# A change to a kernel

A Trainium2 kernel in Tile for eight cores. Each change is traced through the code before it is run; then its result is given, and at the end why.

## The inputs

From the reference program:

~~~python
D_MODEL = 2048
BATCH = 1
SEQ = 1024
DEPTH = 1
D_MIX = D_MODEL
CONV_K = 4
S5_WIDTH = D_MIX // 4
S5_GROUP = 16
S5_NGROUPS = S5_WIDTH // S5_GROUP
S5_STATE = 64
S5_DT_MIN = 1e-3
S5_DT_MAX = 1e-1
ML_HEADS = 4
ML_DV = 192
ML_DQK = ML_DV // 2
ML_WIDTH = ML_HEADS * ML_DV
ML_QK_DIM = ML_HEADS * ML_DQK
ML_CHUNK = 64
SSD_WIDTH = D_MIX - S5_WIDTH - ML_WIDTH
SSD_HEADDIM = 64
SSD_HEADS = SSD_WIDTH // SSD_HEADDIM
SSD_GROUPS = 4
SSD_RATIO = SSD_HEADS // SSD_GROUPS
SSD_STATE = 128
SSD_CHUNK = 128
SSD_CONV_DIM = SSD_WIDTH + 2 * SSD_GROUPS * SSD_STATE
SSD_DT_MIN = 1e-3
SSD_DT_MAX = 1e-1
IN_SIZES = (S5_WIDTH, S5_WIDTH,
            2 * ML_QK_DIM, ML_WIDTH,
            ML_HEADS, ML_HEADS, ML_WIDTH,
            ML_WIDTH,
            SSD_CONV_DIM, SSD_HEADS, SSD_WIDTH)
N_IN = sum(IN_SIZES)
DEEPNORM_ALPHA = (2.0 * DEPTH) ** 0.25
DEEPNORM_BETA = (8.0 * DEPTH) ** -0.25
EPS = 1e-5
kernel_name = 'hybrid_s5_mlstm_ssd_parallel_heads'
~~~

The reference program's inputs, by name, type and shape, before any split over the cores:

~~~text
x: bfloat16 [1, 1024, 2048]
w_in: bfloat16 [1, 2048, 6676]
w_out: bfloat16 [1, 2048, 2048]
ln_g: bfloat16 [1, 2048]
ln_b: bfloat16 [1, 2048]
s5_lambda_re: bfloat16 [1, 32, 64]
s5_lambda_im: bfloat16 [1, 32, 64]
s5_log_step: bfloat16 [1, 32]
s5_b_re: bfloat16 [1, 32, 64, 16]
s5_b_im: bfloat16 [1, 32, 64, 16]
s5_c_re: bfloat16 [1, 32, 16, 64]
s5_c_im: bfloat16 [1, 32, 16, 64]
s5_d: bfloat16 [1, 512]
s5_w_glu: bfloat16 [1, 512, 512]
s5_b_glu: bfloat16 [1, 512]
ml_conv_w: bfloat16 [1, 4, 768]
ml_conv_b: bfloat16 [1, 768]
ml_i_bias: bfloat16 [1, 4]
ml_f_bias: bfloat16 [1, 4]
ml_norm_g: bfloat16 [1, 768]
ssd_conv_w: bfloat16 [1, 4, 1792]
ssd_conv_b: bfloat16 [1, 1792]
ssd_dt_bias: bfloat16 [1, 12]
ssd_a_log: bfloat16 [1, 12]
ssd_d: bfloat16 [1, 12]
ssd_norm_g: bfloat16 [1, 768]
~~~

## The kernel

This version passes the check below. Parts that the changes do not touch are left out, as marked.

~~~python
import numpy as np
import concourse.bass as bass
from concourse import mybir
from concourse.libnrt import (PhysicalAddress, get_dma_mask_from_physical, logical_to_physical_core_id)
from concourse.kernels.custom_comms.subchip_allgather import plan as pair_plan
from concourse.kernels.custom_comms.operand import DstId, remote_transfer
A = mybir.ActivationFunctionType
OP = mybir.AluOpType
BF = mybir.dt.bfloat16
F32 = mybir.dt.float32
RG = [list(range(8))]
D = 2048
T = 1024
ALPHA = 2.0 ** 0.25
EPS = 1e-5
C_U, C_ZS5, C_Q, C_K, C_V = 0, 512, 1024, 1408, 1792
C_I, C_F, C_O, C_Z = 2560, 2564, 2568, 3336
C_X, C_B, C_C, C_DT, C_ZS = 4104, 4872, 5384, 5896, 5908
HT = 512
NH = 2
BIG = 1.0e30
MAGIC = 12582912.0
TWO_PI = 6.283185
def input_shard_spec():
    return {}
def kernel(tc, ins, outs):
# ... lines 27 to 29 left out
    half = pid % 2
    V, S, P, G, SY = nc.vector, nc.scalar, nc.tensor, nc.gpsimd, nc.sync
    ds = bass.ds
# ... lines 33 to 44 left out
    with ExitStack() as es:
        es.enter_context(nc.allow_non_contiguous_dma(reason="parameter columns"))
        es.enter_context(nc.allow_low_precision(reason="bf16 activations"))
        cp = es.enter_context(tc.tile_pool(name="cp", bufs=1))
        ep_cm = tc.tile_pool(name="ep", bufs=1, side="right")
        ep = ep_cm.__enter__()
        st = ep
        dr = es.enter_context(tc.tile_pool(name="dr", bufs=2, space=bass.MemoryType.DRAM))
        psA = es.enter_context(tc.tile_pool(name="psA", bufs=3, space=bass.MemoryType.PSUM))
        psS = es.enter_context(tc.tile_pool(name="psS", bufs=1, space=bass.MemoryType.PSUM))
        psB = es.enter_context(tc.tile_pool(name="psB", bufs=4, space=bass.MemoryType.PSUM))
        def bank(dt=F32, n=512):
            return psB.tile([128, n], dt, name="pb", tag="pb")
        xt = [cp.tile([128, 8, T], BF, name="xt%d" % i) for i in range(2)]
        def xk(k, a, b):
            return xt[k // 8][:, k % 8, a:b]
        cst = cp.tile([128, 512], F32, name="cst")
        S.dma_start(out=cst[:], in_=cdram[:])
        wBC = ep.tile([128, 16, 128], BF, name="wBC")
        wQK = ep.tile([128, 16, 96], BF, name="wQK")
        wX = ep.tile([128, 16, 103], BF, name="wX")
        wU = ep.tile([128, 16, 128], BF, name="wU")
        wT = cp.tile([128, 16, 384], BF, name="wT")
        def wload(eng, t, o, n, col, k0=0, k1=16):
            eng.dma_start(out=t[:, k0:k1, o:o + n], in_=wr[:, k0:k1, ds(col, n)])
        def xload(eng, k):
            eng.dma_start_transpose(out=xt[k // 8][:, k % 8:k % 8 + 1, :], in_=x[:, k * 128:(k + 1) * 128])
# ... lines 72 to 88 left out
        NI = 17
        iot = st.tile([128, NI], F32, name="iot")
        G.iota(iot[:, 0:8], pattern=[[-1, 8]], base=7, channel_multiplier=0, allow_small_or_imprecise_dtypes=True)
        G.iota(iot[:, 8:17], pattern=[[1, 9]], base=0, channel_multiplier=0, allow_small_or_imprecise_dtypes=True)
        iok = st.tile([128, 129], F32, name="iok")
        G.iota(iok[:], pattern=[[1, 129]], base=0, channel_multiplier=0, allow_small_or_imprecise_dtypes=True)
        identf, trif, negm, onesf = cst[:, 0:128], cst[:, 128:256], cst[:, 256:384], cst[:, 384:512]
        identb = cp.tile([128, 128], BF, name="identb")
        V.tensor_copy(out=identb[:], in_=identf)
        NPAR = 64
        pbs, pars = [], []
        for i in range(4):
            pbi = st.tile([128, NPAR], BF, name="pb16%d" % i)
            V.memset(pbi[:], 0.0)
            pbs.append(pbi)
            pars.append(cp.tile([128, NPAR], F32, name="par%d" % i))
        def sect(c):
            return 0 if c < 25 else (1 if c < 34 else (2 if c < 40 else 3))
        def cload(p0, n, col, ap, eng=None):
            (eng or G).dma_start(out=pbs[sect(col)][p0:p0 + n, col:col + ap.shape[-1]], in_=ap)
        def conv_load(p0, n, col, wname, bname, c0):
            cload(p0, n, col, ins[wname][0][:, ds(c0, n)].rearrange("k c -> c k"))
        PLR, PLI, PST, PSD, PBG, PGM, PGS = 34, 36, 38, 40, 44, 48, 54
# ... lines 112 to 119 left out
        sB = st.tile([128, 2, 2, 16], BF, name="sB")
        for ri, nm in ((0, "s5_b_re"), (1, "s5_b_im")):
            G.dma_start(out=sB[:, ri], in_=ins[nm][0][ds(pid * 4, 4)].rearrange("(a g) p c -> (g p) a c", a=2))
        sC = st.tile([64, 2, 2, 64], BF, name="sC")
# ... lines 124 to 127 left out
        PQ, PK, PX, PB, PC = 0, 5, 10, 15, 20
        convb = {"Q": [(0, 96, "ml_conv_b", half * 384 + head * 96)],
                 "X": [(0, 64, "ssd_conv_b", ssd_main), (64, 96, "ssd_conv_b", ssd_shr)]}
        browB = ep.tile([1, 128], BF, name="browB")
        G.dma_start(out=browB[:], in_=ins["ssd_conv_b"][:, ds(half * 512 + head * 128 + 768, 128)])
        browQ = {}
        for nm, n in (("Q", 96), ("X", 96)):
            dg = ep.tile([128, 4, n], BF, name="dg" + nm)
# ... lines 136 to 142 left out
        conv_load(64, 32, PX, "ssd_conv_w", "ssd_conv_b", ssd_shr)
        def bload(col, ap):
            n = ap.shape[-1]
            G.dma_start(out=pbs[sect(col)][:, col:col + n], in_=ap.partition_broadcast(128))
        PI, PA, PD, PS = 25, 29, 31, 33
# ... lines 148 to 158 left out
        def pc(c, n=1, p=128):
            return pars[sect(c)][0:p, c:c + n]
        V.tensor_copy(out=pars[2][:], in_=pbs[2][:])
        V.tensor_scalar(out=pars[0][:, 0:25], in0=pbs[0][:, 0:25], scalar1=0.5, scalar2=None, op0=OP.mult)
        step = st.tile([128, 2], F32, name="step")
        S.activation(out=step[:], in_=pc(PST, 2), func=A.Exp)
        sre = st.tile([128, 2], F32, name="sre")
        V.tensor_mul(out=sre[:], in0=pc(PLR, 2), in1=step[:])
        sim = st.tile([128, 2], F32, name="sim")
        V.tensor_mul(out=sim[:], in0=pc(PLI, 2), in1=step[:])
        def frac(out, in_, off=0.0):
            t = st.tile(list(in_.shape), F32, name="frt", tag="frt%d" % (in_.free_size()))
            if off:
                V.tensor_scalar(out=out, in0=in_, scalar1=off, scalar2=None, op0=OP.add)
                in_ = out
            V.tensor_scalar(out=t[:], in0=in_, scalar1=MAGIC, scalar2=MAGIC, op0=OP.add, op1=OP.subtract)
            V.tensor_tensor(out=out, in0=in_, in1=t[:], op=OP.subtract)
        turn = st.tile([128, 2], F32, name="turn")
        V.tensor_scalar(out=turn[:], in0=sim[:], scalar1=float(1.0 / (2 * np.pi)), scalar2=None, op0=OP.mult)
        frac(turn[:], turn[:])
        ang = st.tile([128, 2, NI], F32, name="ang")
        V.tensor_tensor(out=ang[:], in0=iot[:].unsqueeze(1).to_broadcast([128, 2, NI]),
                        in1=turn[:].unsqueeze(2).to_broadcast([128, 2, NI]), op=OP.mult)
        frac(ang[:], ang[:])
        mag = st.tile([128, 2, NI], F32, name="mag")
        V.tensor_tensor(out=mag[:], in0=iot[:].unsqueeze(1).to_broadcast([128, 2, NI]),
                        in1=sre[:].unsqueeze(2).to_broadcast([128, 2, NI]), op=OP.mult)
        S.activation(out=mag[:], in_=mag[:], func=A.Exp)
        r8 = cp.tile([128, 2], F32, name="r8")
        S.activation(out=r8[:], in_=sre[:], func=A.Exp, scale=8.0)
        t8 = st.tile([128, 2], F32, name="t8")
        V.tensor_scalar(out=t8[:], in0=turn[:], scalar1=8.0, scalar2=None, op0=OP.mult)
        frac(t8[:], t8[:])
        angk = st.tile([128, 2, 129], F32, name="angk")
        V.tensor_tensor(out=angk[:], in0=iok[:].unsqueeze(1).to_broadcast([128, 2, 129]),
                        in1=t8[:].unsqueeze(2).to_broadcast([128, 2, 129]), op=OP.mult)
        frac(angk[:], angk[:])
        angc = st.tile([128, 2, NI], F32, name="angc")
        frac(angc[:], ang[:], 0.25)
        angkc = st.tile([128, 2, 129], F32, name="angkc")
        frac(angkc[:], angk[:], 0.25)
        pw = st.tile([128, 2, 2, NI], F32, name="pw")
        S.activation(out=pw[:, 0], in_=angc[:], func=A.Sin, scale=TWO_PI)
        S.activation(out=pw[:, 1], in_=ang[:], func=A.Sin, scale=TWO_PI)
        cosk = cp.tile([128, 2, 129], F32, name="cosk")
        S.activation(out=cosk[:], in_=angkc[:], func=A.Sin, scale=TWO_PI)
        sink = cp.tile([128, 2, 3, 129], F32, name="sink")
        last_sin = S.activation(out=sink[:, :, 0], in_=angk[:], func=A.Sin, scale=TWO_PI)
        V.tensor_scalar(out=sink[:, :, 1], in0=sink[:, :, 0], scalar1=-1.0, scalar2=None, op0=OP.mult)
# ... lines 208 to 210 left out
        q1 = st.tile([128, 8, 2], F32, name="q1")
        lr, li = pc(PLR, 2), pc(PLI, 2)
        V.tensor_scalar(out=q1[:, 0], in0=pw[:, 0, :, 9], scalar1=-1.0, scalar2=None, op0=OP.add)
        lbi = pw[:, 1, :, 9]
        V.tensor_mul(out=q1[:, 1], in0=lr, in1=lr)
        V.tensor_mul(out=q1[:, 2], in0=li, in1=li)
        V.tensor_add(out=q1[:, 1], in0=q1[:, 1], in1=q1[:, 2])
        V.reciprocal(out=q1[:, 1], in_=q1[:, 1])
        V.tensor_mul(out=q1[:, 2], in0=q1[:, 0], in1=lr)
        V.tensor_mul(out=q1[:, 3], in0=lbi, in1=li)
        V.tensor_add(out=q1[:, 2], in0=q1[:, 2], in1=q1[:, 3])
        V.tensor_mul(out=q1[:, 2], in0=q1[:, 2], in1=q1[:, 1])
        V.tensor_mul(out=q1[:, 3], in0=lbi, in1=lr)
        V.tensor_mul(out=q1[:, 4], in0=q1[:, 0], in1=li)
        V.tensor_sub(out=q1[:, 3], in0=q1[:, 3], in1=q1[:, 4])
        V.tensor_mul(out=q1[:, 3], in0=q1[:, 3], in1=q1[:, 1])
        qr = q1[:, 2].unsqueeze(2).to_broadcast([128, 2, 16])
        qi = q1[:, 3].unsqueeze(2).to_broadcast([128, 2, 16])
        bb = st.tile([128, 2, 2, 16], F32, name="bb")
        bt = st.tile([128, 2, 16], F32, name="bt")
        V.tensor_mul(out=bb[:, 0], in0=sB[:, 0], in1=qr)
        V.tensor_mul(out=bt[:], in0=sB[:, 1], in1=qi)
        V.tensor_sub(out=bb[:, 0], in0=bb[:, 0], in1=bt[:])
        bt2 = st.tile([128, 2, 16], F32, name="bt2")
        V.tensor_mul(out=bb[:, 1], in0=sB[:, 0], in1=qi)
        V.tensor_mul(out=bt2[:], in0=sB[:, 1], in1=qr)
        V.tensor_add(out=bb[:, 1], in0=bb[:, 1], in1=bt2[:])
        cT = st.tile([128, 2, 2, 16], F32, name="cT")
# ... lines 239 to 245 left out
        Bp = st.tile([128, 2, 2, 240], BF, name="Bp")
        V.memset(Bp[:], 0.0)
        CPz = st.tile([128, 2, 2, 256], BF, name="CPz")
# ... lines 249 to 251 left out
        VT = st.tile([128, 2, 2, 128], BF, name="VT")
        ta = st.tile([128, 9, 16], F32, name="ta")
        tb = st.tile([128, 9, 16], F32, name="tb")
        for pr in range(2):
            def pwb(ri, lo, n):
                return pw[:, ri, pr, lo:lo + n].unsqueeze(2).to_broadcast([128, n, 16])
            def mb(t, ri, n):
                return t[:, ri, pr].unsqueeze(1).to_broadcast([128, n, 16])
# ... lines 260 to 273 left out
        CPO = cp.tile([128, 2, 4, 128], BF, name="CPO")
# ... lines 275 to 278 left out
        Vs = cp.tile([128, 2, 2, 128], BF, name="Vs")
# ... lines 280 to 284 left out
        Tg = cp.tile([128, 4, 128], BF, name="Tg")
        hd = st.tile([128, 4], F32, name="hd")
        V.tensor_scalar(out=hd[:], in0=pbs[3][:, PSD:PSD + 4], scalar1=0.5, scalar2=None, op0=OP.mult)
# ... lines 288 to 297 left out
        Mext = cp.tile([128, 1 + T], F32, name="Mext")
        V.memset(Mext[:, 0:1], 0.0)
        Fc = cp.tile([128, 9], F32, name="Fc")
        V.memset(Fc[:, 0:1], 0.0)
        zcol = cp.tile([128, 1], F32, name="zcol")
        V.memset(zcol[:], 0.0)
        wO = cp.tile([128, 16, 1024], BF, name="wO")
        wG = cp.tile([128, 4, 512], BF, name="wG")
        wor = ins["w_out"][0].rearrange("(k p) n -> p k n", p=128)
        def proj_ch(wt, m, h, pool=None):
            ps = psA.tile([128, HT], F32, name="pa", tag="pa") if pool is None else pool.tile([128, HT], F32, name="s5p", tag="s5p")
            for k in range(16):
                P.matmul(out=ps[0:m, :], lhsT=wt[:, k, 0:m], rhs=xk(k, h * HT, (h + 1) * HT),
                         start=(k == 0), stop=(k == 15))
            return ps
        def pair_gather(cx, i, dst, src):
            for arm in tc.SwitchCoreId([mybir.EngineType.Pool], n=128):
                me = pair_plan(2, 0)[arm.pa.phys]
                trs = []
                for w in me.writes:
                    pa = PhysicalAddress.from_phys(w.dst)
                    trs.append(remote_transfer(dst_ids=[DstId(rid=pa.rid, pnc=pa.pnc)], dma_engine_mask=w.engines,
                                               remote_sem=cx.sems[i].sem, src=src[:], dst=dst[:, me.rank]))
                cx.remote_dma_fused(trs)
            cx.wait_inc(cx.sems[i], 16, acquire=[dst[:]])
        cin, dgs = {}, {}
        onesb = ep.tile([1, HT], BF, name="onesb")
        V.memset(onesb[:], 1.0)
        V.tensor_scalar(out=browB[:], in0=browB[:], scalar1=0.5, scalar2=None, op0=OP.mult)
        for nm, n, pcol in (("B", 128, PB), ("Q", 96, PQ), ("X", 96, PX)):
            kk_ = n if n == 128 else n + 1
            t = ep.tile([128, 3 + T], BF, name="cin" + nm)
            V.memset(t[:, 0:3], 0.0)
            dg = browQ[nm] if n < 128 else ep.tile([128, 4, n], BF, name="dg" + nm)
# ... lines 332 to 338 left out
        def conv_silu(nm, ps, pcol, h, out):
            t, n, kk_ = cin[nm]
            o = h * HT
            with tc.issue_after(last_sin.ins):
                S.activation(out=t[0:n, 3 + o:3 + o + HT], in_=ps[0:n, :], func=A.Copy)
            pcv = bank()
            for kk in range(4):
                ke = kk_ if kk == 3 else n
                P.matmul(out=pcv[0:n, :], lhsT=dgs[nm][0:ke, kk], rhs=t[0:ke, o + kk:o + kk + HT], start=(kk == 0),
                         stop=(kk == 3 and n < 128))
            if n == 128:
                P.matmul(out=pcv[:], lhsT=browB[:], rhs=onesb[:], start=False, stop=True)
            th = ep.tile([128, HT], BF, name="th", tag="th", bufs=2)
            S.activation(out=th[0:n, :], in_=pcv[0:n, :], func=A.Tanh)
            V.scalar_tensor_tensor(out=out, in0=th[0:n, :], scalar=1.0, in1=pcv[0:n, :], op0=OP.add, op1=OP.mult)
        pr2 = [cp.tile([128, 2, T], BF, name="pr2%d" % h) for h in range(2)]
        xs_ = []
        for h in range(NH):
            xsnd = ep.tile([128, T], BF, name="xsnd%d" % h)
# ... lines 358 to 363 left out
        with tc.collective(replica_groups=RG, shared_outs=[pr2[0][:], pr2[1][:]], sems=3) as cx:
            passed = cx.remote_sem_update_broadcast(cx.sems[2]).ins
            for h in range(NH):
                if h:
                    conv_silu("B", psb[h], PB, h, xs_[h][:, 0:HT])
                conv_silu("Q", psq[h], PQ, h, xs_[h][0:96, HT:T])
                pair_gather(cx, h, pr2[h], xs_[h])
            cx.wait_inc(cx.sems[2], passed.remote_sem_inc(), acquire_for_writing=[pr2[0][:]])
        G.tensor_copy(out=wG[0:1, 0, 0:1], in_=pr2[1][0:1, 0, 0:1])
        SY.dma_start(out=wG[:], in_=ins["s5_w_glu"][0].rearrange("(k p) n -> p k n", p=128))
        for kk in range(8):
            G.tensor_copy(out=wO[0:1, 2 * kk, 0:1], in_=pr2[1][0:1, 0, 0:1])
            SY.dma_start(out=wO[:, 2 * kk:2 * kk + 2], in_=wor[:, 2 * kk:2 * kk + 2, ds(half * 1024, 1024)])
        Bc = [pr2[h][:, 0, 0:HT] for h in range(2)]
        Cc = [pr2[h][:, 1, 0:HT] for h in range(2)]
        qc = [pr2[h][0:96, 0, HT:T] for h in range(2)]
        kc = [pr2[h][0:96, 1, HT:T] for h in range(2)]
        xc = cp.tile([128, T], BF, name="xc")
        gt = cp.tile([128, 8, 4], F32, name="gt")
        for h in range(NH):
            psx = proj_ch(wX, 103, h)
            grow = ep.tile([7, HT], F32, name="grow", tag="y2")
            S.activation(out=grow[:], in_=psx[96:103, :], func=A.Copy)
            conv_silu("X", psx, PX, h, xc[0:96, h * HT:(h + 1) * HT])
            pgt = bank(F32, 28)
            for c in range(4):
                P.transpose(out=pgt[:, 7 * c:7 * c + 7], in_=grow[:, c * 128:(c + 1) * 128], identity=identf[0:7, 0:7])
            pgv = pgt[:].rearrange("p (c g) -> p c g", c=4)
            gts = gt[:, 4 * h:4 * h + 4]
            V.tensor_copy(out=gts[:, :, 0:1], in_=pgv[:, :, 0:1])
            V.tensor_scalar(out=gts[:, :, 1:2], in0=pgv[:, :, 4:5], scalar1=-1.0, scalar2=None, op0=OP.mult)
            V.tensor_copy(out=gts[:, :, 2:3], in_=pgv[:, :, ds(half + 5, 1)])
            V.tensor_copy(out=gts[:, :, 3:4], in_=pgv[:, :, ds((half + 1) % 2 + 5, 1)])
        V.tensor_copy(out=pars[1][:], in_=pbs[1][:])
        gsgn = cp.tile([128, 4], F32, name="gsgn")
        V.memset(gsgn[:], 1.0)
        V.memset(gsgn[:, 1:2], -1.0)
        gbias = cp.tile([128, 4], F32, name="gbias")
        V.tensor_mul(out=gbias[:], in0=pc(PI, 4), in1=gsgn[:])
        gcoef = cp.tile([128, 3], F32, name="gcoef")
        V.memset(gcoef[:], -1.0)
        aexp = st.tile([128, 2], F32, name="aexp")
        S.activation(out=aexp[:], in_=pc(PA, 2), func=A.Exp)
        V.tensor_scalar(out=gcoef[:, 1:3], in0=aexp[:], scalar1=-1.0, scalar2=None, op0=OP.mult)
        V.tensor_add(out=gt[:], in0=gt[:], in1=gbias[:].unsqueeze(1).to_broadcast([128, 8, 4]))
        ga = ep.tile([128, 8, 3], F32, name="ga")
        S.activation(out=ga[:], in_=gt[:, :, 1:4], func=A.Abs)
        S.activation(out=ga[:], in_=ga[:], func=A.Exp, scale=-1.0)
        S.activation(out=ga[:], in_=ga[:], func=A.Ln, bias=1.0)
        sp = cp.tile([128, 8, 3], F32, name="sp")
        V.scalar_tensor_tensor(out=sp[:], in0=gt[:, :, 1:4], scalar=0.0, in1=ga[:], op0=OP.max, op1=OP.add)
        vals = ep.tile([128, 8, 3], F32, name="vals")
        V.tensor_mul(out=vals[:], in0=sp[:], in1=gcoef[:].unsqueeze(1).to_broadcast([128, 8, 3]))
        pg = bank(F32, 48)
        vf = vals[:].rearrange("p a b -> p (a b)")
        P.matmul(out=pg[:, 0:24], lhsT=trif, rhs=vf, start=True, stop=True)
        P.matmul(out=pg[:, 24:48], lhsT=onesf, rhs=vf, start=True, stop=True)
        cum = cp.tile([128, 16, 3], F32, name="cum")
        V.tensor_copy(out=cum[:].rearrange("p a b -> p (a b)"), in_=pg[:])
        cw, tot = cum[:, 0:8], cum[:, 8:16]
        V.tensor_tensor_scan(out=Fc[:, 1:9], data0=tot[:, :, 0], data1=zcol[:].to_broadcast([128, 8]), initial=0.0,
                             op0=OP.add, op1=OP.add)
        Ft = cp.tile([128, 8], F32, name="Ft")
        V.tensor_add(out=Ft[:], in0=cw[:, :, 0], in1=Fc[:, 0:8])
        bj = cp.tile([128, 8], F32, name="bj")
        V.tensor_sub(out=bj[:], in0=gt[:, :, 0], in1=Ft[:])
        SC = float(96 ** -0.5)
        lnsc = cp.tile([128, 1], F32, name="lnsc")
        V.memset(lnsc[:], float(np.log(96 ** -0.5)))
        Dm, Ct, qt = [], [], []
        diagD = cp.tile([96, 96], BF, name="diagD")
        V.tensor_scalar(out=diagD[:, 0:64], in0=identf[0:96, 0:64], scalar1=pc(PD, 1, 96), scalar2=None, op0=OP.mult)
        V.tensor_scalar(out=diagD[:, 64:96], in0=identf[0:96, 64:96], scalar1=pc(PD + 1, 1, 96), scalar2=None, op0=OP.mult)
        ex = cp.tile([128, 8, 8], F32, name="ex")
        sc3 = cp.tile([128, 8, 2, 3], F32, name="sc3")
        V.tensor_copy(out=sc3[:, :, 0, 0:2], in_=sp[:, :, 1:2].to_broadcast([128, 8, 2]))
        V.tensor_copy(out=sc3[:, :, 0, 2:3], in_=sp[:, :, 2:3])
        def dmats(h):
            c0 = 4 * h
            pbb = bank()
            pam = bank()
            pas = bank()
            for c in range(4):
                P.transpose(out=pbb[:, c * 128:(c + 1) * 128], in_=bj[:, c0 + c:c0 + c + 1].to_broadcast([128, 128]), identity=identf)
                P.transpose(out=pam[:, c * 128:(c + 1) * 128], in_=cw[:, c0 + c, 1:2].to_broadcast([128, 128]), identity=identf)
                P.transpose(out=pas[:, c * 128:(c + 1) * 128], in_=cw[:, c0 + c, 2:3].to_broadcast([128, 128]), identity=identf)
            Ms = Mext[:, 1 + h * HT:1 + (h + 1) * HT]
            V.tensor_tensor_scan(out=Ms, data0=pbb[:], data1=zcol[:].to_broadcast([128, HT]),
                                 initial=Mext[:, h * HT:h * HT + 1], op0=OP.max, op1=OP.max)
            D_ = cp.tile([128, 3, 4, 128], BF, name="Dm%d" % h)
            for e_, (src, col, sc_) in enumerate(((Ms, bj, -1.0), (pam[:], cw[:, :, 1], 1.0), (pas[:], cw[:, :, 2], 1.0))):
                Em = cp.tile([128, 4, 128], F32, name="Em", tag="Em", bufs=2)
                for c in range(4):
                    V.scalar_tensor_tensor(out=Em[:, c], in0=src[:, c * 128:(c + 1) * 128], scalar=col[:, c0 + c:c0 + c + 1],
                                           in1=negm, op0=OP.subtract, op1=(OP.subtract if e_ == 0 else OP.add))
                S.activation(out=D_[:, e_], in_=Em[:], func=A.Exp, scale=sc_, **({} if e_ else {"bias": lnsc[:, 0:1]}))
            Dm.append(D_)
            C_ = cp.tile([128, 2, HT], BF, name="Ct%d" % h)
            S.activation(out=C_[:, 0], in_=pam[:], func=A.Exp)
            S.activation(out=C_[:, 1], in_=pas[:], func=A.Exp)
            V.tensor_mul(out=C_[:], in0=C_[:], in1=Cc[h].unsqueeze(1).to_broadcast([128, 2, HT]))
            Ct.append(C_)
            q_ = cp.tile([96, HT], BF, name="qt%d" % h)
            for c in range(4):
                S.activation(out=q_[:, c * 128:(c + 1) * 128], in_=Ms[0:96, c * 128:(c + 1) * 128], func=A.Exp, scale=-1.0,
                             bias=Mext[0:96, (c0 + c) * 128:(c0 + c) * 128 + 1])
            V.scalar_tensor_tensor(out=q_[:], in0=qc[h], scalar=SC, in1=q_[:], op0=OP.mult, op1=OP.mult)
            qt.append(q_)
            pm = bank(F32, 4)
            for c in range(4):
                P.matmul(out=pm[:, c:c + 1], lhsT=Ms[:, c * 128:(c + 1) * 128], rhs=identf[:, 0:1], start=True, stop=True)
            V.scalar_tensor_tensor(out=ex[:, 7, c0:c0 + 4], in0=pm[:], scalar=-1.0, in1=Ft[:, c0:c0 + 4], op0=OP.mult, op1=OP.subtract)
            Mse = Mext[:, h * HT:h * HT + HT].rearrange("p (c t) -> p c t", t=128)[:, :, 0]
            Mee = Mext[:, 1 + h * HT:1 + h * HT + HT].rearrange("p (c t) -> p c t", t=128)[:, :, 127]
            V.tensor_sub(out=ex[:, 0, c0:c0 + 4], in0=bj[:, c0:c0 + 4], in1=Mee)
            V.tensor_sub(out=ex[:, 1, c0:c0 + 4], in0=Mse, in1=Mee)
            V.tensor_sub(out=ex[:, 2:4, c0:c0 + 4], in0=tot[:, c0:c0 + 4, 1].unsqueeze(1).to_broadcast([128, 2, 4]), in1=cw[:, c0:c0 + 4, 1].unsqueeze(1).to_broadcast([128, 2, 4]))
            V.tensor_sub(out=ex[:, 4, c0:c0 + 4], in0=tot[:, c0:c0 + 4, 2], in1=cw[:, c0:c0 + 4, 2])
            V.tensor_copy(out=ex[:, 5:7, c0:c0 + 4], in_=tot[:, c0:c0 + 4, 1:3].rearrange("p c b -> p b c"))
            S.activation(out=ex[:, 0:8, c0:c0 + 4], in_=ex[:, 0:8, c0:c0 + 4], func=A.Exp)
            V.tensor_mul(out=sc3[:, c0:c0 + 4, 1], in0=sc3[:, c0:c0 + 4, 0], in1=ex[:, 2:5, c0:c0 + 4].rearrange("p b c -> p c b"))
        def s5core():
            wsc = ep.tile([128, 2, 2, 129], F32, name="wsc")
            V.memset(wsc[:, :, :, 0:1], 0.0)
            pv = psS.tile([128, 512], F32, name="s5p", tag="s5p")
            for pr in range(2):
                for ri in range(2):
                    for g2 in range(2):
                        P.matmul(out=pv[64 * g2:64 * g2 + 64, (pr * 2 + ri) * 128:(pr * 2 + ri + 1) * 128],
                                 lhsT=Vs[:, ri, pr, 64 * g2:64 * g2 + 64], rhs=U[:, 2 * pr + g2, :], start=True, stop=True)
            pvv = pv[:].rearrange("p (a r k) -> p a r k", a=2, r=2)
            m1 = ep.tile([128, 2, 2, 128], F32, name="m1", tag="m1")
            m2 = ep.tile([128, 2, 2, 128], F32, name="m2", tag="m2")
            V.tensor_mul(out=m1[:], in0=pvv, in1=cosk[:, :, 1:129].unsqueeze(2).to_broadcast([128, 2, 2, 128]))
            for ri in range(2):
                V.tensor_mul(out=m2[:, :, ri], in0=pvv[:, :, 1 - ri], in1=sink[:, :, ri, 1:129])
            V.tensor_add(out=m1[:], in0=m1[:], in1=m2[:])
            for pr in range(2):
                for ri in range(2):
                    V.tensor_tensor_scan(out=wsc[:, pr, ri, 1:129], data0=r8[:, pr:pr + 1].to_broadcast([128, 128]),
                                         data1=m1[:, pr, ri], initial=wsc[:, pr, ri, 0:1], op0=OP.mult, op1=OP.add)
            n1 = ep.tile([128, 2, 2, 128], F32, name="n1", tag="m1")
            n2 = ep.tile([128, 2, 2, 128], F32, name="n2", tag="m2")
            wv = wsc[:, :, :, 0:128]
            V.tensor_mul(out=n1[:], in0=wv, in1=cosk[:, :, 0:128].unsqueeze(2).to_broadcast([128, 2, 2, 128]))
            for ri in range(2):
                V.tensor_mul(out=n2[:, :, ri], in0=wv[:, :, 1 - ri], in1=sink[:, :, 1 + ri, 0:128])
            sst = ep.tile([128, 2, 2, 128], BF, name="sst")
            V.tensor_add(out=sst[:], in0=n1[:], in1=n2[:])
            py = psS.tile([128, 512], F32, name="s5p", tag="s5p")
            for g in range(4):
                o_ = py[:, g * 128:(g + 1) * 128]
                P.matmul(out=o_, lhsT=Tg[:, g], rhs=U[:, g, :], start=True, stop=False)
                for ri in range(2):
                    P.matmul(out=o_, lhsT=CPO[:, ri, g], rhs=sst[:, g // 2, ri, :], start=False, stop=(ri == 1))
            y2 = ep.tile([128, 512], F32, name="y2", tag="y2")
            S.activation(out=y2[:], in_=py[:], func=A.Square)
            V.tensor_scalar(out=y2[:], in0=y2[:], scalar1=0.17886, scalar2=1.0, op0=OP.mult, op1=OP.add)
            V.tensor_mul(out=y2[:], in0=y2[:], in1=py[:])
            S.activation(out=y2[:], in_=y2[:], func=A.Tanh, scale=1.5957691216057308)
            gy = ep.tile([128, 512], BF, name="gy")
            V.scalar_tensor_tensor(out=gy[:], in0=y2[:], scalar=1.0, in1=py[:], op0=OP.add, op1=OP.mult)
            gd = dr.tile([8, 16, 4, 128], BF, name="gd", tag="gd")
            SY.dma_start(out=gd[:].rearrange("i c g k -> (i c) g k"), in_=gy[:].rearrange("p (g k) -> p g k", g=4))
            gT = ep.tile([64, 8, 128], BF, name="gT")
            for g in range(4):
                SY.dma_start(out=gT[16 * g:16 * g + 16], in_=gd[:, :, g, :].rearrange("i c k -> c i k"))
            for h in range(NH):
                gv = gT[:, :, h * 64:(h + 1) * 64].rearrange("p i (c k) -> p c k i", c=4)
                for two in range(2):
                    S.activation(out=snd5[0:64, :, two, h].rearrange("p c (k i) -> p c k i", i=8), in_=gv, func=A.Copy)
        rcv0 = cp.tile([128, 8, 196], BF, name="rcv0")
        Cst, Cstb, Sst, Sstb = {}, {}, {}, {}
        snd = [cp.tile([128, 4, 2, 196], BF, name="snd%d" % h) for h in range(2)]
        vzg = {}
        def tproj(h):
            c0 = 4 * h
            v1 = cp.tile([128, 4, 97], BF, name="v1", tag="v1", bufs=2)
            G.memset(v1[:, :, 96:97], 1.0)
            zg = cp.tile([128, 4, 192], BF, name="zg", tag="zg", bufs=2)
            Gm = cp.tile([128, 4, 96], BF, name="Gm", tag="Gm", bufs=2)
            for c in range(4):
                pt = psA.tile([128, HT], F32, name="pa", tag="pa")
                t0 = (c0 + c) * 128
                for k in range(16):
                    P.matmul(out=pt[:, 0:384], lhsT=xk(k, t0, t0 + 128), rhs=wT[:, k, :], start=(k == 0), stop=(k == 15))
                tht = cp.tile([128, 288], BF, name="tht", tag="tht", bufs=2)
                S.activation(out=v1[:, c, 0:96], in_=pt[:, 0:96], func=A.Copy)
                S.activation(out=tht[:], in_=pt[:, 96:384], func=A.Tanh, scale=0.5)
                V.scalar_tensor_tensor(out=zg[:, c], in0=tht[:, 96:288], scalar=1.0, in1=pt[:, 192:384],
                                       op0=OP.add, op1=OP.mult)
                V.scalar_tensor_tensor(out=Gm[:, c], in0=tht[:, 0:96], scalar=1.0, in1=zg[:, c, 0:96], op0=OP.add, op1=OP.mult)
            vzg[h] = (v1, zg, Gm)
        def chunks(h, anchor=None):
            ssq4 = cp.tile([128, 4, 2], F32, name="ssq4", tag="ssq4", bufs=2)
            for c in range(4):
                if anchor is not None and c > 0:
                    with tc.issue_after(anchor.ins):
                        chunk(h, c, ssq4)
                else:
                    chunk(h, c, ssq4)
            for two in range(2):
                V.tensor_copy(out=snd[h][:, :, two, 192:194], in_=ssq4[:])
                V.tensor_tensor(out=snd[h][:, :, two, 194:196], in0=ssq4[:], in1=snd[h][:, :, two, 192:194], op=OP.subtract)
        def chunk(h, c, ssq4):
            c0 = 4 * h
            v1, zg, Gm = vzg[h]
            if True:
# ... lines 572 to 578 left out
                Btm = cp.tile([128, 128], BF, name="Btm", tag="Btm", bufs=2)
                S.activation(out=Btm[:], in_=pt[:, 0:128], func=A.Copy)
                ktm = cp.tile([128, 96], BF, name="ktm", tag="ktm", bufs=2)
                S.activation(out=ktm[:], in_=pt[:, 128:224], func=A.Copy, scale=ex[:, 0, cc:cc + 1])
                x3 = cp.tile([128, 2, 96], BF, name="x3", tag="x3", bufs=2)
# ... lines 584 to 590 left out
                Pd = cp.tile([128, 3, 128], BF, name="Pd", tag="Pd", bufs=2)
# ... lines 592 to 604 left out
                rd = cp.tile([128, 2], F32, name="rd", tag="rd", bufs=2)
# ... lines 606 to 611 left out
                junk = cp.tile([128, 96], BF, name="junk", tag="junk", bufs=2)
                S.activation(out=junk[:], in_=ph[:, 0:96], func=A.Square, scale=rd[:, 1:2], accum_out=ssq4[:, c, 0:1])
                junk2 = cp.tile([128, 96], BF, name="junk2", tag="junk2", bufs=2)
                S.activation(out=junk2[:], in_=ysd, func=A.Square, accum_out=ssq4[:, c, 1:2])
                if cc < 7:
                    Cst[cc + 1] = cp.tile([96, 97], F32, name="Cst", tag="Cst", bufs=2)
                    Sst[cc + 1] = cp.tile([128, 96], F32, name="Sst", tag="Sst", bufs=2)
                    Cstb[cc + 1] = cp.tile([96, 97], BF, name="Cstb", tag="Cstb", bufs=2)
                    Sstb[cc + 1] = cp.tile([128, 96], BF, name="Sstb", tag="Sstb", bufs=2)
                    pst = bank(F32, 256)
                    P.matmul(out=pst[:, 0:96], lhsT=Btm[:], rhs=x3[:, 1], start=True, stop=True)
                    P.matmul(out=pst[0:96, 128:225], lhsT=ktm[:], rhs=v1[:, c], start=True, stop=True)
                    if cc == 0:
                        V.tensor_copy(out=Sst[1][:], in_=pst[:, 0:96])
                        V.tensor_copy(out=Cst[1][:], in_=pst[0:96, 128:225])
                    else:
                        for hh, sl in ((0, slice(0, 64)), (1, slice(64, 96))):
                            V.scalar_tensor_tensor(out=Sst[cc + 1][:, sl], in0=Sst[cc][:, sl], scalar=ex[:, 5 + hh, cc:cc + 1],
                                                   in1=pst[:, sl], op0=OP.mult, op1=OP.add)
                        V.scalar_tensor_tensor(out=Cst[cc + 1][:], in0=Cst[cc][:], scalar=ex[0:96, 1, cc:cc + 1],
                                               in1=pst[0:96, 128:225], op0=OP.mult, op1=OP.add)
                    S.activation(out=Sstb[cc + 1][:], in_=Sst[cc + 1][:], func=A.Copy)
                    S.activation(out=Cstb[cc + 1][:], in_=Cst[cc + 1][:], func=A.Copy)
        dmats(0)
        snd5 = cp.tile([128, 4, 2, 2, 128], BF, name="snd5")
        upm = ep.tile([64, 8, 128], BF, name="upm", tag="m2")
        thz = ep.tile([128, T], BF, name="thz", tag="m1")
        for h in range(NH):
            psu = proj_ch(wU, 128, h)
            S.activation(out=upm[:, :, h * 64:(h + 1) * 64], in_=psu[0:64, :].rearrange("p (k j) -> p j k", j=8), func=A.Copy)
            S.activation(out=thz[64:128, h * HT:(h + 1) * HT], in_=psu[64:128, :], func=A.Tanh, scale=0.5)
            zv = thz[64:128, h * HT:(h + 1) * HT]
            V.scalar_tensor_tensor(out=zv, in0=zv, scalar=1.0, in1=psu[64:128, :], op0=OP.add, op1=OP.mult)
            G.tensor_scalar(out=snd5[64:128, :, :, h], in0=zv.rearrange("p (c t) -> p c t", c=4).unsqueeze(2).to_broadcast([64, 4, 2, 128]), scalar1=0.25, scalar2=None, op0=OP.mult)
        ud = dr.tile([8, 16, 4, 128], BF, name="ud", tag="ud")
        for g in range(4):
            SY.dma_start(out=ud[:, :, g, :].rearrange("j c k -> c j k"), in_=upm[16 * g:16 * g + 16])
        U = ep.tile([128, 4, 128], BF, name="U")
        SY.dma_start(out=U[:], in_=ud[:].rearrange("j c g k -> (j c) g k"))
        tproj(0)
        for t_, c_, n_, nm_ in ((pbs[3], PBG, 4, "s5_b_glu"), (pbs[3], PGM, 6, "ml_norm_g"), (pbs[3], PGS, 6, "ssd_norm_g")):
            SY.dma_start(out=t_[:, c_:c_ + n_], in_=ins[nm_][0].rearrange("(m p) -> p m", p=128))
        chunks(0)
        with tc.collective(replica_groups=RG, shared_outs=[rcv0[:]], sems=1) as c0_:
# ... lines 656 to 658 left out
        s5core()
        dmats(1)
        tproj(1)
        ep_cm.__exit__(None, None, None)
        lt = es.enter_context(tc.tile_pool(name="lt", bufs=1, side="right", reuse_waits="tile"))
        rcv = [rcv0, lt.tile([128, 8, 196], BF, name="rcv1")]
        rcv5 = lt.tile([128, 8, 256], BF, name="rcv5")
        mvr = [lt.tile([128, 8, 2], F32, name="mvr%d" % h) for h in range(2)]
        mix5 = lt.tile([128, 4, 2, 128], BF, name="mix5")
        lng = lt.tile([128, 1024], BF, name="lng")
        lnb = lt.tile([128, 1024], BF, name="lnb")
        xres = [lt.tile([128, 1024], BF, name="xres%d" % h) for h in range(2)]
        def rsqrt(x_, n):
            y = lt.tile([128, n], F32, name="rsy", tag="rsy%d" % n, bufs=2)
            t_ = lt.tile([128, n], F32, name="rst", tag="rst%d" % n, bufs=2)
            I32 = mybir.dt.int32
            V.tensor_scalar(out=t_[:].bitcast(I32), in0=x_.bitcast(I32), scalar1=1, scalar2=None, op0=OP.arith_shift_right)
            V.tensor_scalar(out=y[:].bitcast(I32), in0=t_[:].bitcast(I32), scalar1=-1.0, scalar2=1597463007.0, op0=OP.mult, op1=OP.add)
            for it in range(3):
                V.scalar_tensor_tensor(out=t_[:], in0=x_, scalar=-0.5, in1=y[:], op0=OP.mult, op1=OP.mult)
                V.tensor_mul(out=t_[:], in0=t_[:], in1=y[:])
                V.scalar_tensor_tensor(out=(x_ if it == 2 else y[:]), in0=t_[:], scalar=1.5, in1=y[:], op0=OP.add, op1=OP.mult)
        def to_first(sem, dst, src):
            for arm in tc.SwitchCoreId([mybir.EngineType.Pool], n=512):
                rank = arm.logical % 8
                first = arm.logical - rank
                def phys(r):
                    return logical_to_physical_core_id(first + r, arm.node_id_4)
                pa = PhysicalAddress.from_phys(phys(0))
                masks = [get_dma_mask_from_physical(phys(r), phys(0)) for r in range(8)]
                cx.remote_dma(dst[:, rank], src, remote_sem=sem, pid=pa.pnc, routing_id=pa.rid, dma_engine_mask=masks[rank])
                if rank == 0:
                    cx.wait_inc(sem, sum(bin(m).count("1") for m in masks), acquire=[dst])
        def exchange5():
            n5 = cx.remote_dma_broadcast_einops(rcv5[:], snd5[:].rearrange("p c b h f -> p (c b) (h f)"), remote_sem=cx.sems[2],
                                                rearrange="R p S f -> S p R f")
            cx.wait_inc(cx.sems[2], n5, acquire=[rcv5[:]])
        def glu():
            gpk = lt.tile([128, 4, 256], BF, name="gpk")
            zpk = lt.tile([128, 4, 256], BF, name="zpk")
# ... lines 699 to 703 left out
            for m in range(4):
# ... lines 705 to 707 left out
                tg = lt.tile([128, 256], BF, name="tg", tag="tg", bufs=2)
                S.activation(out=tg[:], in_=pt[:], func=A.Tanh, scale=0.5, bias=bgh[:, m:m + 1])
                V.scalar_tensor_tensor(out=mix5[:, m].rearrange("p h t -> p (h t)"), in0=tg[:], scalar=1.0, in1=zpk[:, m], op0=OP.add, op1=OP.mult)
        def exchange(h):
            n1_ = cx.remote_dma_broadcast_einops(rcv[h][:], snd[h][:].rearrange("p c b f -> p (c b) f"), remote_sem=cx.sems[h],
                                                 rearrange="R p S f -> S p R f")
            cx.wait_inc(cx.sems[h], n1_, acquire=[rcv[h][:]])
        mixs = {}
        anchors = {}
        def front(h):
            mix = lt.tile([128, 12, 128], BF, name="mix", tag="mix", bufs=2)
            ssv = lt.tile([128, 8, 2], F32, name="ssv", tag="ssv")
            rc = rcv[h]
            V.tensor_add(out=ssv[:], in0=rc[:, :, 192:194], in1=rc[:, :, 194:196])
            nr = lt.tile([128, 8], F32, name="nr", tag="nr")
# ... lines 723 to 728 left out
            mn = lt.tile([128, 12, 128], BF, name="mn", tag="mn")
# ... lines 730 to 737 left out
            for q in range(3):
                pt = bank(BF, 512) if h else psA.tile([128, 512], BF, name="pa", tag="pa")
# ... lines 740 to 749 left out
        def back_ml(h):
            mix = mixs[h]
            po = [psA.tile([128, 512], F32, name="pa", tag="pa") for _ in range(2)]
            pos[h] = po
            for k in range(4, 16):
                for n in range(2):
                    P.matmul(out=po[n][:], lhsT=mix[:, k - 4], rhs=wO[:, k, n * 512:(n + 1) * 512], start=(k == 4), stop=False)
        def back(h):
# ... lines 758 to 761 left out
            res = lt.tile([128, 1024], F32, name="res", tag="res")
            bst = lt.tile([128, 2, 6], F32, name="bst", tag="bst")
# ... lines 764 to 767 left out
            mv = lt.tile([128, 2], F32, name="mv%d" % h)
# ... lines 769 to 771 left out
            st4 = lt.tile([128, 8], F32, name="st4", tag="st4")
# ... lines 773 to 781 left out
            nb = lt.tile([128, 2, 512], BF, name="nb%d" % h)
            nm = lt.tile([128, 2, 512], BF, name="nm", tag="nm")
# ... lines 784 to 800 left out
        V.tensor_copy(out=pars[3][:], in_=pbs[3][:])
        V.tensor_scalar(out=pars[3][:, PGM:PGM + 6], in0=pars[3][:, PGM:PGM + 6], scalar1=0.25, scalar2=None, op0=OP.mult)
        bgh = cp.tile([128, 4], F32, name="bgh")
        V.tensor_scalar(out=bgh[:], in0=pc(PBG, 4), scalar1=0.5, scalar2=None, op0=OP.mult)
# ... lines 805 to 821 left out
~~~

## The check

Each version is built for the chip and then run in the instruction-level simulator with its race detector on. The run must end, and the outputs must be finite and agree with the reference within bounds. A version can fail by a data race, a semaphore race, a deadlock, NaN or inf, wrong values, a read of memory that it has not written, or a refusal by the build. The simulator fills memory that was never written with NaN and refuses most reads of bytes that still belong to an earlier tile. Tile gives a tile its slot at its first write; tiles of one tag take their slots in the order in which the code first writes them, while other ready work may be reordered; a deadlock over slots is found when the kernel is built.

## Change 1, to the kernel above

~~~diff
--- before.py
+++ after.py
@@ -380,20 +380,6 @@
         kc = [pr2[h][0:96, 1, HT:T] for h in range(2)]
         xc = cp.tile([128, T], BF, name="xc")
         gt = cp.tile([128, 8, 4], F32, name="gt")
-        for h in range(NH):
-            psx = proj_ch(wX, 103, h)
-            grow = ep.tile([7, HT], F32, name="grow", tag="y2")
-            S.activation(out=grow[:], in_=psx[96:103, :], func=A.Copy)
-            conv_silu("X", psx, PX, h, xc[0:96, h * HT:(h + 1) * HT])
-            pgt = bank(F32, 28)
-            for c in range(4):
-                P.transpose(out=pgt[:, 7 * c:7 * c + 7], in_=grow[:, c * 128:(c + 1) * 128], identity=identf[0:7, 0:7])
-            pgv = pgt[:].rearrange("p (c g) -> p c g", c=4)
-            gts = gt[:, 4 * h:4 * h + 4]
-            V.tensor_copy(out=gts[:, :, 0:1], in_=pgv[:, :, 0:1])
-            V.tensor_scalar(out=gts[:, :, 1:2], in0=pgv[:, :, 4:5], scalar1=-1.0, scalar2=None, op0=OP.mult)
-            V.tensor_copy(out=gts[:, :, 2:3], in_=pgv[:, :, ds(half + 5, 1)])
-            V.tensor_copy(out=gts[:, :, 3:4], in_=pgv[:, :, ds((half + 1) % 2 + 5, 1)])
         V.tensor_copy(out=pars[1][:], in_=pbs[1][:])
         gsgn = cp.tile([128, 4], F32, name="gsgn")
         V.memset(gsgn[:], 1.0)
@@ -405,28 +391,49 @@
         aexp = st.tile([128, 2], F32, name="aexp")
         S.activation(out=aexp[:], in_=pc(PA, 2), func=A.Exp)
         V.tensor_scalar(out=gcoef[:, 1:3], in0=aexp[:], scalar1=-1.0, scalar2=None, op0=OP.mult)
-        V.tensor_add(out=gt[:], in0=gt[:], in1=gbias[:].unsqueeze(1).to_broadcast([128, 8, 4]))
-        ga = ep.tile([128, 8, 3], F32, name="ga")
-        S.activation(out=ga[:], in_=gt[:, :, 1:4], func=A.Abs)
-        S.activation(out=ga[:], in_=ga[:], func=A.Exp, scale=-1.0)
-        S.activation(out=ga[:], in_=ga[:], func=A.Ln, bias=1.0)
         sp = cp.tile([128, 8, 3], F32, name="sp")
-        V.scalar_tensor_tensor(out=sp[:], in0=gt[:, :, 1:4], scalar=0.0, in1=ga[:], op0=OP.max, op1=OP.add)
-        vals = ep.tile([128, 8, 3], F32, name="vals")
-        V.tensor_mul(out=vals[:], in0=sp[:], in1=gcoef[:].unsqueeze(1).to_broadcast([128, 8, 3]))
-        pg = bank(F32, 48)
-        vf = vals[:].rearrange("p a b -> p (a b)")
-        P.matmul(out=pg[:, 0:24], lhsT=trif, rhs=vf, start=True, stop=True)
-        P.matmul(out=pg[:, 24:48], lhsT=onesf, rhs=vf, start=True, stop=True)
         cum = cp.tile([128, 16, 3], F32, name="cum")
-        V.tensor_copy(out=cum[:].rearrange("p a b -> p (a b)"), in_=pg[:])
+        ncw = cp.tile([128, 8, 3], F32, name="ncw")
         cw, tot = cum[:, 0:8], cum[:, 8:16]
-        V.tensor_tensor_scan(out=Fc[:, 1:9], data0=tot[:, :, 0], data1=zcol[:].to_broadcast([128, 8]), initial=0.0,
-                             op0=OP.add, op1=OP.add)
         Ft = cp.tile([128, 8], F32, name="Ft")
-        V.tensor_add(out=Ft[:], in0=cw[:, :, 0], in1=Fc[:, 0:8])
         bj = cp.tile([128, 8], F32, name="bj")
-        V.tensor_sub(out=bj[:], in0=gt[:, :, 0], in1=Ft[:])
+        sc3 = cp.tile([128, 8, 2, 3], F32, name="sc3")
+        def xproj(h):
+            psx = proj_ch(wX, 103, h)
+            grow = ep.tile([7, HT], F32, name="grow", tag="grow", bufs=2)
+            S.activation(out=grow[:], in_=psx[96:103, :], func=A.Copy)
+            pgt = bank(F32, 28)
+            for c in range(4):
+                P.transpose(out=pgt[:, 7 * c:7 * c + 7], in_=grow[:, c * 128:(c + 1) * 128], identity=identf[0:7, 0:7])
+            pgv = pgt[:].rearrange("p (c g) -> p c g", c=4)
+            hc = slice(4 * h, 4 * h + 4)
+            gts = gt[:, hc]
+            V.tensor_copy(out=gts[:, :, 0:1], in_=pgv[:, :, 0:1])
+            V.tensor_scalar(out=gts[:, :, 1:2], in0=pgv[:, :, 4:5], scalar1=-1.0, scalar2=None, op0=OP.mult)
+            V.tensor_copy(out=gts[:, :, 2:3], in_=pgv[:, :, ds(half + 5, 1)])
+            V.tensor_copy(out=gts[:, :, 3:4], in_=pgv[:, :, ds((half + 1) % 2 + 5, 1)])
+            V.tensor_add(out=gts, in0=gts, in1=gbias[:].unsqueeze(1).to_broadcast([128, 4, 4]))
+            ga = ep.tile([128, 4, 3], F32, name="ga", tag="ga", bufs=2)
+            S.activation(out=ga[:], in_=gts[:, :, 1:4], func=A.Abs)
+            S.activation(out=ga[:], in_=ga[:], func=A.Exp, scale=-1.0)
+            S.activation(out=ga[:], in_=ga[:], func=A.Ln, bias=1.0)
+            V.scalar_tensor_tensor(out=sp[:, hc], in0=gts[:, :, 1:4], scalar=0.0, in1=ga[:], op0=OP.max, op1=OP.add)
+            vals = ep.tile([128, 4, 3], F32, name="vals", tag="vals", bufs=2)
+            V.tensor_mul(out=vals[:], in0=sp[:, hc], in1=gcoef[:].unsqueeze(1).to_broadcast([128, 4, 3]))
+            pg = bank(F32, 24)
+            vf = vals[:].rearrange("p a b -> p (a b)")
+            P.matmul(out=pg[:, 0:12], lhsT=trif, rhs=vf, start=True, stop=True)
+            P.matmul(out=pg[:, 12:24], lhsT=onesf, rhs=vf, start=True, stop=True)
+            V.tensor_copy(out=cum[:].rearrange("p (two a) b -> p two (a b)", two=2)[:, :, 12 * h:12 * h + 12],
+                          in_=pg[:].rearrange("p (two f) -> p two f", two=2))
+            V.tensor_tensor_scan(out=Fc[:, 1 + 4 * h:5 + 4 * h], data0=tot[:, hc, 0], data1=zcol[:].to_broadcast([128, 4]),
+                                 initial=Fc[:, 4 * h:4 * h + 1], op0=OP.add, op1=OP.add)
+            V.tensor_add(out=Ft[:, hc], in0=cw[:, hc, 0], in1=Fc[:, 4 * h:4 * h + 4])
+            V.tensor_sub(out=bj[:, hc], in0=gt[:, hc, 0], in1=Ft[:, hc])
+            V.tensor_scalar(out=ncw[:, hc], in0=cw[:, hc], scalar1=-1.0, scalar2=None, op0=OP.mult)
+            V.tensor_copy(out=sc3[:, hc, 0, 0:2], in_=sp[:, hc, 1:2].to_broadcast([128, 4, 2]))
+            V.tensor_copy(out=sc3[:, hc, 0, 2:3], in_=sp[:, hc, 2:3])
+            conv_silu("X", psx, PX, h, xc[0:96, h * HT:(h + 1) * HT])
         SC = float(96 ** -0.5)
         lnsc = cp.tile([128, 1], F32, name="lnsc")
         V.memset(lnsc[:], float(np.log(96 ** -0.5)))
@@ -435,9 +442,8 @@
         V.tensor_scalar(out=diagD[:, 0:64], in0=identf[0:96, 0:64], scalar1=pc(PD, 1, 96), scalar2=None, op0=OP.mult)
         V.tensor_scalar(out=diagD[:, 64:96], in0=identf[0:96, 64:96], scalar1=pc(PD + 1, 1, 96), scalar2=None, op0=OP.mult)
         ex = cp.tile([128, 8, 8], F32, name="ex")
-        sc3 = cp.tile([128, 8, 2, 3], F32, name="sc3")
-        V.tensor_copy(out=sc3[:, :, 0, 0:2], in_=sp[:, :, 1:2].to_broadcast([128, 8, 2]))
-        V.tensor_copy(out=sc3[:, :, 0, 2:3], in_=sp[:, :, 2:3])
+        negb = cp.tile([128, 128], BF, name="negb")
+        V.tensor_copy(out=negb[:], in_=negm)
         def dmats(h):
             c0 = 4 * h
             pbb = bank()
@@ -451,16 +457,19 @@
             V.tensor_tensor_scan(out=Ms, data0=pbb[:], data1=zcol[:].to_broadcast([128, HT]),
                                  initial=Mext[:, h * HT:h * HT + 1], op0=OP.max, op1=OP.max)
             D_ = cp.tile([128, 3, 4, 128], BF, name="Dm%d" % h)
-            for e_, (src, col, sc_) in enumerate(((Ms, bj, -1.0), (pam[:], cw[:, :, 1], 1.0), (pas[:], cw[:, :, 2], 1.0))):
-                Em = cp.tile([128, 4, 128], F32, name="Em", tag="Em", bufs=2)
-                for c in range(4):
-                    V.scalar_tensor_tensor(out=Em[:, c], in0=src[:, c * 128:(c + 1) * 128], scalar=col[:, c0 + c:c0 + c + 1],
-                                           in1=negm, op0=OP.subtract, op1=(OP.subtract if e_ == 0 else OP.add))
-                S.activation(out=D_[:, e_], in_=Em[:], func=A.Exp, scale=sc_, **({} if e_ else {"bias": lnsc[:, 0:1]}))
+            Em = cp.tile([128, 4, 128], F32, name="Em", tag="Em", bufs=2)
+            for c in range(4):
+                V.scalar_tensor_tensor(out=Em[:, c], in0=Ms[:, c * 128:(c + 1) * 128], scalar=bj[:, c0 + c:c0 + c + 1],
+                                       in1=negm, op0=OP.subtract, op1=OP.subtract)
+            S.activation(out=D_[:, 0], in_=Em[:], func=A.Exp, scale=-1.0, bias=lnsc[:, 0:1])
             Dm.append(D_)
             C_ = cp.tile([128, 2, HT], BF, name="Ct%d" % h)
-            S.activation(out=C_[:, 0], in_=pam[:], func=A.Exp)
-            S.activation(out=C_[:, 1], in_=pas[:], func=A.Exp)
+            for e_, pa_ in ((1, pam), (2, pas)):
+                S.activation(out=C_[:, e_ - 1], in_=pa_[:], func=A.Exp)
+                for c in range(4):
+                    P.matmul(out=pa_[:, c * 128:(c + 1) * 128], lhsT=identb[:], rhs=negb[:], start=False, stop=True, skip_group_check=True)
+                for c in range(4):
+                    S.activation(out=D_[:, e_, c], in_=pa_[:, c * 128:(c + 1) * 128], func=A.Exp, bias=ncw[:, c0 + c, e_:e_ + 1])
             V.tensor_mul(out=C_[:], in0=C_[:], in1=Cc[h].unsqueeze(1).to_broadcast([128, 2, HT]))
             Ct.append(C_)
             q_ = cp.tile([96, HT], BF, name="qt%d" % h)
@@ -632,7 +641,9 @@
                                                in1=pst[0:96, 128:225], op0=OP.mult, op1=OP.add)
                     S.activation(out=Sstb[cc + 1][:], in_=Sst[cc + 1][:], func=A.Copy)
                     S.activation(out=Cstb[cc + 1][:], in_=Cst[cc + 1][:], func=A.Copy)
+        xproj(0)
         dmats(0)
+        xproj(1)
         snd5 = cp.tile([128, 4, 2, 2, 128], BF, name="snd5")
         upm = ep.tile([64, 8, 128], BF, name="upm", tag="m2")
         thz = ep.tile([128, T], BF, name="thz", tag="m1")
@@ -648,6 +659,8 @@
             SY.dma_start(out=ud[:, :, g, :].rearrange("j c k -> c j k"), in_=upm[16 * g:16 * g + 16])
         U = ep.tile([128, 4, 128], BF, name="U")
         SY.dma_start(out=U[:], in_=ud[:].rearrange("j c g k -> (j c) g k"))
+        dmats(1)
+        s5core()
         tproj(0)
         for t_, c_, n_, nm_ in ((pbs[3], PBG, 4, "s5_b_glu"), (pbs[3], PGM, 6, "ml_norm_g"), (pbs[3], PGS, 6, "ssd_norm_g")):
             SY.dma_start(out=t_[:, c_:c_ + n_], in_=ins[nm_][0].rearrange("(m p) -> p m", p=128))
@@ -656,8 +669,6 @@
             n0_ = c0_.remote_dma_broadcast_einops(rcv0[:], snd[0][:].rearrange("p c b f -> p (c b) f"), remote_sem=c0_.sems[0],
                                                   rearrange="R p S f -> S p R f")
             c0_.wait_inc(c0_.sems[0], n0_, acquire=[rcv0[:]])
-        s5core()
-        dmats(1)
         tproj(1)
         ep_cm.__exit__(None, None, None)
         lt = es.enter_context(tc.tile_pool(name="lt", bufs=1, side="right", reuse_waits="tile"))
@@ -674,10 +685,10 @@
             I32 = mybir.dt.int32
             V.tensor_scalar(out=t_[:].bitcast(I32), in0=x_.bitcast(I32), scalar1=1, scalar2=None, op0=OP.arith_shift_right)
             V.tensor_scalar(out=y[:].bitcast(I32), in0=t_[:].bitcast(I32), scalar1=-1.0, scalar2=1597463007.0, op0=OP.mult, op1=OP.add)
-            for it in range(3):
+            for it in range(2):
                 V.scalar_tensor_tensor(out=t_[:], in0=x_, scalar=-0.5, in1=y[:], op0=OP.mult, op1=OP.mult)
                 V.tensor_mul(out=t_[:], in0=t_[:], in1=y[:])
-                V.scalar_tensor_tensor(out=(x_ if it == 2 else y[:]), in0=t_[:], scalar=1.5, in1=y[:], op0=OP.add, op1=OP.mult)
+                V.scalar_tensor_tensor(out=(x_ if it == 1 else y[:]), in0=t_[:], scalar=1.5, in1=y[:], op0=OP.add, op1=OP.mult)
         def to_first(sem, dst, src):
             for arm in tc.SwitchCoreId([mybir.EngineType.Pool], n=512):
                 rank = arm.logical % 8
~~~

### Trace

1. Hunks in order.
 - The eager `wX` loop goes, and with it `grow` on tag `y2`.
 - A new tile `ncw` [128,8,3] appears.
 - `negb` [128,128] bf16 replaces the `sc3` fills.
 - `dmats`: `Em` stays only for e_=0. For e_=1,2, `negb` is added by a matmul with `start=False` into the banks of `pam` and `pas`.
 - Calls: `xproj(0)`, `dmats(0)`, `xproj(1)`. `dmats(1)` and `s5core()` move before `tproj(0)`.
 - `rsqrt` runs two iterations.

2. Does `xproj` write everything per half? `hc` is 0:4, then 4:8. `pg[:, 0:12]` and `pg[:, 12:24]` come from two closed groups. The copy views `cum` as [128,2,24] and writes columns 12h..12h+12 of each half: rows 0-3 and 8-11 for h=0, 4-7 and 12-15 for h=1. `cw` is rows 0-7 and `tot` is rows 8-15, so the halves land correctly. The scan writes `Fc` 1:5 from initial `Fc[:,0:1]` (memset to 0), then 5:9 from `Fc[:,4:5]`, which h=0 wrote. The running sum equals the old eight-column scan.

3. Does `dmats(0)` read anything of half 1? It reads `bj`, `cw`, `tot`, `Ft`, `sc3` at c0:c0+4 = 0:4 and `ncw[:, c0+c]` for 0..3, all written by `xproj(0)`. `Ms` for h=0 starts from `Mext[:,0:1]`, which is memset. `dmats(1)` starts from `Mext[:,512:513]`, written by `dmats(0)`, and comes after `xproj(1)`. Each name has its writer first.

4. Slots: `pb` has 4. `xproj(0)` takes `pgt`, `pg`, then `pcv`. `dmats` takes `pbb`, `pam`, `pas`, `pm`, at most four live at once. `pbb` is released by the scan, and `pm` needs only `Ms`. `xproj(1)` reuses slots whose readers are all earlier. `psx` holds one of three `psA` slots until `conv_silu` copies it, and nothing before that copy asks for a fourth. No slot cycle is visible.

5. `s5core` before `tproj(0)`: `m1` and `m2` are held by `thz` and `upm`, whose last readers (the GpSimd scaling, the `ud` stores) precede it in the code. `U` is loaded before it, `snd5` exists, and `y2` now has a single user. `rcv0` and `snd` are untouched by it. `ep` still closes after `tproj(1)`, so `wX` and `wU` remain valid. This closes.

6. `rsqrt` with `range(2)`: `it == 1` writes `x_`, so the result still reaches its destination. The magic-constant start is good to a few parts in a thousand. Two Newton steps leave around 5e-6 relative error, below bf16 rounding. Harmless.

7. Algebra of the mask. The old code formed exp(`pam` − `cw` + `negm`). The new one forms `pam` + `identb`ᵀ·`negb`, then exp with bias `ncw` = −`cw`, indices 1 and 2 matching `pam` and `pas`. The product with the identity gives `negb` itself, in the same orientation. The left-out lines fill `negm`; if it holds 0 and a large negative number such as `BIG`, bf16 represents it finitely. Operands are legal: bf16 by bf16 from SBUF into fp32 PSUM. The algebra holds if the matmul really adds.

8. Does it add? The writers of the bank are `P.transpose(out=pam[:, c * 128:(c + 1) * 128], ...)` for c=0..3, four separate fp32 operations into one 2 KiB bank (512 fp32). The adders are `P.matmul(out=pa_[:, c * 128:(c + 1) * 128], lhsT=identb[:], rhs=negb[:], start=False, stop=True, skip_group_check=True)`. The Trainium skill's PSUM page states that an operation with `first_mm` clears the written-bits of the whole bank over the quadrants it writes, not only of its own columns, and that an fp32 transpose sets the bits of its outputs.

9. Hand run, taking each transpose as its own group with `first_mm`.
 - c=0: bits cleared, columns 0-127 set.
 - c=1: the whole bank is cleared, columns 128-255 set.
 - c=2: the same; only 256-383 set.
 - c=3: only 384-511 set. The data of all four blocks is still intact.
 Then `S.activation(out=C_[:, e_ - 1], in_=pa_[:], func=A.Exp)` reads the right data; an engine read changes no bit. Mask matmul c=0 without `first_mm`: bits of 0-127 clear, so it overwrites and the block becomes `negb` alone. c=1 and c=2 likewise. c=3 has its bits set and adds.

10. Could the transpose leave the bits alone? The same page says a 1- or 2-byte transpose clears the bank whatever its flag. For fp32 the flag decides, and the printed call passes none. Without `first_mm`, a transpose might instead accumulate onto an earlier tile where bits are set; existing uses such as `pbb`, which reuses slots, need an overwrite, so the flag is presumably on. `skip_group_check=True` turns off a check that would object to an addition into a closed group; it does not change a bit.

11. Consequence: for c=0..2 of each half, `D_[:, 1]` and `D_[:, 2]` become exp(−`cw`) on unmasked entries, without the `pam` term. `cw` there is a running sum of negative log decays (`gcoef` = −exp), so the factor exceeds 1 instead of lying at or below 1. The lines of `chunk` that read `Dm` are left out, but these are the SSD decay matrices. Growth is exp of a chunk's total decay: most likely finite, with overflow possible only for large totals.

12. Ordering in the same place: activation reads of `pa_` precede the matmul writes and later activations follow them, all on one tile, so Tile serialises them by bank. No race.

13. Weighing: placement, slots and half-slicing close. The masked addition into a bank whose bits the later transposes cleared stands, on every schedule, provided the transposes carry `first_mm`. The forecast is finite but wrong SSD decays; inf is the second possibility, and a pass remains if the transposes do not clear the neighbours' bits.

Verdict before the run: it gives wrong values (chance of passing: 34 in 100).

### Result

The version was refused by the build.

~~~text
ValueError: Not enough space for pool "ep" with 60.15625 kb per partition, max_allocated=0 in MemoryType.SB. There was 58.03125 kb per partition left
Pool allocated at kernel.py:57
~~~

## Trying a fix

The build asks 60.15625 kb per partition for pool `ep` and finds 58.03125 kb left, an excess of 2.125 kb, or 2176 bytes. Change 1 moves `grow` from tag `y2`, where it shared 2048 bytes, to its own tag `grow` with `bufs=2`: 4096 bytes more. With 32-byte rounding, `ga` and `vals` go from 96 to 128 bytes each: 64 more. In `cp`, `ncw` (96) and `negb` (256) take 352 bytes from what is left. A repair must free at least 2176 bytes of `ep`. One buffer of the new tag frees only 2048, so it falls 128 short. Returning `grow` to tag `y2` frees 4096. Both `xproj` calls precede the `y2` tile of `s5core`, and every `grow` is last read by its four transposes, so sharing stays possible.

~~~diff
--- before.py
+++ after.py
@@ -401,5 +401,5 @@
         def xproj(h):
             psx = proj_ch(wX, 103, h)
-            grow = ep.tile([7, HT], F32, name="grow", tag="grow", bufs=2)
+            grow = ep.tile([7, HT], F32, name="grow", tag="y2")
             S.activation(out=grow[:], in_=psx[96:103, :], func=A.Copy)
             pgt = bank(F32, 28)
~~~

Pool `ep` falls to 56.15625 kb, 1.875 kb under the limit. The one `y2` slot goes to `grow` twice, then to `y2`, each after the last read of the one before, so no slot cycle appears. The hidden risk is the mask matmul with `start=False`: if each transpose clears the bits of its bank, blocks 0 to 2 are overwritten and the values are wrong. That risk outweighs the space margin. Chance of passing: 42 in 100.

The patched version produced NaN or inf.

~~~text
concourse.bass_interp.WorkerFailure: Worker process crashed during simulation: 1 (exit code 1)
Worker 1 raised bass_rust.NonfiniteError: dt.float32@pb_947_set:[[512, 128], [1, 128]]_acted has 1653 nonfinite elements, 10.089111328125%
~~~

### A second try, on top of the first

The first fault is gone: pool `ep` fits and the run reaches `dmats`, where the fault that steps 8 and 9 found shows, with the inf of step 13. The message's 1653 elements are 10.089 percent of 16384, one 128 by 128 block of a `pb` tile with rows of 512, as `D_[:, e_, c]` reads. 1653 is also 57*58/2: partitions 71 to 127 of a triangular mask. That fits exp(-`cw`), large by partition, with the `pam` or `pas` term lost. Each `P.transpose` cleared the bank's written-bits, so the `start=False` mask overwrote blocks 0 to 2. A repair must set a block's bits just before its mask is added. `C_` needs the unmasked bank first, so each block is rebuilt after it by an opening matmul, in both banks.

~~~diff
--- before.py
+++ after.py
@@ -468,5 +468,6 @@
                 S.activation(out=C_[:, e_ - 1], in_=pa_[:], func=A.Exp)
                 for c in range(4):
-                    P.matmul(out=pa_[:, c * 128:(c + 1) * 128], lhsT=identb[:], rhs=negb[:], start=False, stop=True, skip_group_check=True)
+                    P.matmul(out=pa_[:, c * 128:(c + 1) * 128], lhsT=cw[:, c0 + c, e_:e_ + 1].to_broadcast([128, 128]), rhs=identf, start=True, stop=False)
+                    P.matmul(out=pa_[:, c * 128:(c + 1) * 128], lhsT=identb[:], rhs=negb[:], start=False, stop=True)
                 for c in range(4):
                     S.activation(out=D_[:, e_, c], in_=pa_[:, c * 128:(c + 1) * 128], func=A.Exp, bias=ncw[:, c0 + c, e_:e_ + 1])
~~~

The opening matmul gives `cw` of column n in every row, as the transpose did, and sets its columns' bits. The mask then adds, and the next block's opening clears bits but no data. Unmasked exponents fall to 0 or below. Each group closes before the next opens, so `skip_group_check` can go. Risks are a refused mix of fp32 and bf16 in one group, a broadcast `lhsT`, or a later hidden fault; none looks likely. Chance of passing: 80 in 100.

The patched version passed the check.

The first patch alone let the build through and then met the nonfinite values; the second was not tested without the first, and the patched version was not run on a chip. Two sentences of the tries are too strict. Bytes freed in `cp` would also have raised what is left for `ep`, and a block's bits need not be set just before its mask, only set and not cleared in between. The patch cures the fault. It gives up the separate double-buffered `grow` and adds eight fp32 matmuls per `dmats` call, so the contents of `pam` and `pas` are each computed twice. The triangular `negm` and the flag inside `P.transpose` are read from left-out or unprinted code; the count of 1653 fits them.

## Why change 1 failed

Tiles of one tag share slots sized to the largest, and a tile costs its free bytes on every partition, so the seven rows of `grow` cost as much as 128. Before, `tag="y2"` lent it a slot that the pool needed anyway.

The second rule is that of the Trainium skill's PSUM page: an opening write clears the written-bits of its whole bank over the quadrants it writes, and a later write without `first_mm` overwrites where the bit is clear. Data survives the clearing, so `C_` read right values. Before the change the mask was added on VectorE into `Em`, where no written-bit counts.

On a chip. The build refuses this version, so no program exists and nothing reaches a chip.

The trace in hindsight. No step added up SBUF. Step 1 listed the new tiles `ncw` and `negb`, but step 4 counted only PSUM slots. Step 5 noted that "`y2` now has a single user" and closed without pricing the separation. Step 13 then called placement and slots closed, and a refusal for space was not among its outcomes.

The printed tiles would have shown otherwise. `ep` sums to 61600 bytes and the printed `cp` tiles to about 153408. Together they pass the 208 KiB (212992 bytes) that the Trainium skill's SBUF page leaves usable by about 2 KiB, 160 bytes from the message's own shortfall, a difference not resolved here.

Steps 8 and 9 were borne out once the pool fitted: the second run met the lost term and the patched version, which sets each block's bits before its mask, passed. Steps 11 and 13 ranked the outcomes the wrong way round, with finite wrong values first. The first try printed what came second, a nonfinite result; the size of `cw` over a chunk decides this, and no step estimated it.

Step 6 misstated the starting guess of `rsqrt`: it is good to about 3 parts in a hundred, one Newton step brings it to about 2 in a thousand, and two bring it to the 5e-6 that the step gives, so only its first figure is wrong.

To carry over. When a change adds a tile, takes one off a shared tag or gives it more buffers, price it by its free bytes on every partition, however few rows it has, and add up the pools if the printed tiles allow it. When it adds into a PSUM bank, follow the written-bits of each block through every opening write to that bank.
